# A change to a kernel

A Trainium2 kernel in Tile for eight cores. Each change is traced through the code before it is run; then its result is given, and at the end why.

## The inputs

From the reference program:

~~~python
D_MODEL = 1024
BATCH = 1
SEQ = 256
DEPTH = 2
HEAD_DIM = 64
N_GROUPS = 4
GROUP_WIDTH = D_MODEL // N_GROUPS
GROUP_HEADS = GROUP_WIDTH // HEAD_DIM
MIX_WIDTH = N_GROUPS * GROUP_WIDTH
IN_COLS = 9 * GROUP_WIDTH
MOBA_BLOCK = 256
MOBA_TOPK = 3
MOBA_QCHUNK = 16
DILATED_CFGS = ((128, 1), (512, 4), (2048, 16))
BAND = 128
CONV_WIDTH = 31
FFN_CONV_WIDTH = 3
D_FF = 2816
N_MEM = 256
ROPE_THETA = 10000.0
EPS = 1e-6
ATTN_SCALE = HEAD_DIM ** -0.5
kernel_name = 'hybrid_moba_dilated_conformer_block'
_drawn_inputs = setup_float32
def setup_float32(seed: int = 0) -> dict:
    key = jax.random.key(0)
    ks = jax.random.split(key, 24)
    f32 = jnp.float32
    def nrm(k, shape, scale):
        return jax.random.normal(k, shape, f32) * scale
    def gain(k, shape):
        return 1.0 + 0.02 * jax.random.normal(k, shape, f32)
    return {
        'x': nrm(ks[0], (BATCH, SEQ, D_MODEL), 1.0),
        'mem': nrm(ks[1], (BATCH, N_MEM, D_MODEL), 1.0),
        'norm_mix': gain(ks[2], (DEPTH, D_MODEL)),
        'w_in': nrm(ks[3], (DEPTH, D_MODEL, IN_COLS), D_MODEL ** -0.5),
        'q_norm_a': gain(ks[4], (DEPTH, HEAD_DIM)),
        'k_norm_a': gain(ks[5], (DEPTH, HEAD_DIM)),
        'q_norm_b': gain(ks[6], (DEPTH, HEAD_DIM)),
        'k_norm_b': gain(ks[7], (DEPTH, HEAD_DIM)),
        'q_norm_m': gain(ks[8], (DEPTH, HEAD_DIM)),
        'k_norm_m': gain(ks[9], (DEPTH, HEAD_DIM)),
        'mem_norm': gain(ks[10], (DEPTH, D_MODEL)),
        'w_mem_kv': nrm(ks[11], (DEPTH, D_MODEL, 2 * GROUP_WIDTH), D_MODEL ** -0.5),
        'conv_w': nrm(ks[12], (DEPTH, CONV_WIDTH, GROUP_WIDTH), CONV_WIDTH ** -0.5),
        'conv_b': nrm(ks[13], (DEPTH, GROUP_WIDTH), 0.02),
        'conv_ln_g': gain(ks[14], (DEPTH, GROUP_WIDTH)),
        'conv_ln_b': nrm(ks[15], (DEPTH, GROUP_WIDTH), 0.02),
        'w_conv_out': nrm(ks[16], (DEPTH, GROUP_WIDTH, GROUP_WIDTH), GROUP_WIDTH ** -0.5),
        'out_norm': gain(ks[17], (DEPTH, MIX_WIDTH)),
        'w_out': nrm(ks[18], (DEPTH, MIX_WIDTH, D_MODEL), MIX_WIDTH ** -0.5),
        'norm_ffn': gain(ks[19], (DEPTH, D_MODEL)),
        'w_up': nrm(ks[20], (DEPTH, D_MODEL, 2 * D_FF), D_MODEL ** -0.5),
        'ffn_conv_w': nrm(ks[21], (DEPTH, FFN_CONV_WIDTH, 2 * D_FF), FFN_CONV_WIDTH ** -0.5),
        'ffn_conv_b': nrm(ks[22], (DEPTH, 2 * D_FF), 0.02),
        'w_down': nrm(ks[23], (DEPTH, D_FF, D_MODEL), D_FF ** -0.5),
    }
def setup_float32(seed=0):
    import zlib
    import numpy as np
    out = dict(_drawn_inputs(seed))
    spreads = {}
    factors = {'q_norm_a': 7.508,
     'k_norm_a': 6.61,
     'q_norm_b': 7.186,
     'k_norm_b': 6.813,
     'q_norm_m': 5.41,
     'k_norm_m': 5.119,
     'mem_norm': 3.676,
     'conv_ln_g': 4.91,
     'conv_ln_b': 5.162,
     'out_norm': 2.747,
     'norm_ffn': 3.852,
     'ffn_conv_b': 3.697}
    for name, (base, spread) in spreads.items():
        noise = np.random.default_rng([zlib.crc32(name.encode()), seed]).standard_normal(out[name].shape)
        drawn = base * np.exp(spread * noise) if base else spread * noise
        out[name] = __import__('jax').numpy.asarray(drawn.astype(out[name].dtype))
    for name, factor in factors.items():
        out[name] = (out[name] * factor).astype(out[name].dtype)
    return out
def setup_inputs():
    return {k: jnp.asarray(v).astype(jnp.bfloat16) for k, v in setup_float32(0).items()}
~~~

## The kernel

This version passes the check below. Parts that the changes do not touch are left out, as marked.

~~~python
from contextlib import ExitStack
import numpy as np
import ml_dtypes
from concourse import mybir
import concourse.bass as bass
AF = mybir.ActivationFunctionType
ALU = mybir.AluOpType
AX = mybir.AxisListType
ET = mybir.EngineType
f32 = mybir.dt.float32
f16 = mybir.dt.float16
bf = mybir.dt.bfloat16
GROUPS = [list(range(8))]
EPS = 1e-6
NEG = -1e30
LNEXP = "natural_log_exp_and_others"
SILU = "silu_and_others"
GAINS = ("q_norm_a", "k_norm_a", "q_norm_b", "k_norm_b", "q_norm_m", "k_norm_m")
CLAMP = -43.0
DIAG = (16, 26)
def input_shard_spec():
    return {"mem": (None, ("core_a", "core_b", "hbm"), None)}
# ... lines 23 to 33 left out
    bias = []
# ... lines 35 to 44 left out
def kernel(tc, ins, outs):
    nc = tc.nc
    V, S, P, T, D = nc.vector, nc.scalar, nc.gpsimd, nc.tensor, nc.sync
# ... lines 48 to 59 left out
    def dma(out, in_, eng=None):
        i = (eng or D).dma_start(out=out, in_=in_)
        for g in gate[0] or ():
            tc.add_manual_dep(i.ins, g.ins.name, mybir.DependencyInfo(mybir.DependencyClass.Sync, mybir.DependencyReason.DATA), reason="order")
        return i
# ... lines 65 to 68 left out
    with tc.sbuf_pool(name="sb", bufs=1) as sb, tc.psum_pool(name="pp", bufs=1) as pp, \
            tc.manual_schedule(engines={ET.PE, ET.DVE, ET.Activation, ET.Pool}):
        cnt = [0]
        def ps(bank, shape, dt=f32):
            cnt[0] += 1
            n = int(np.prod(shape[1:]))
            t = pp.tile([128, 512 if dt == f32 else 1024], dt, name=f"bank{bank}_{cnt[0]}", tag=f"bank{bank}")
            v = t[0 : shape[0], 0:n]
            if len(shape) == 3:
                v = v.rearrange("p (a b) -> p a b", a=shape[1])
            elif len(shape) == 4:
                v = v.rearrange("p (a b c) -> p a b c", a=shape[1], b=shape[2])
            return v
        def st(shape, dt, name):
            cnt[0] += 1
            return sb.tile(shape, dt, name=f"{name}_{cnt[0]}")
        def sc(shape, dt, name, bufs=1):
            cnt[0] += 1
            return sb.tile(shape, dt, name=f"{name}_{cnt[0]}", tag=name, bufs=bufs)
        def bank_group():
            first = []
            def mm(out, lhsT, rhs, stop=False):
                i = T.matmul(out, lhsT, rhs, start=not first, stop=stop, skip_group_check=True)
                first.append(i)
                return i
            return mm
        def bc_mid(ap, k):
            return ap.unsqueeze(1).to_broadcast([ap.shape[0], k, ap.shape[1]])
        def bc_in(ap, n):
            return ap.unsqueeze(2).to_broadcast([ap.shape[0], ap.shape[1], n])
# ... lines 99 to 103 left out
        idh, cen0, cen1 = hcon[:, 0, :], hcon[:, 1, :], hcon[:, 2, :]
# ... lines 105 to 111 left out
        bias = st([128, 384], f32, "bias")
# ... lines 113 to 122 left out
        wdn = [st([128, 3, 1024], bf, f"wdn{l}") for l in range(2)]
        def load_self(l, parts=1, engs=(None, None)):
            n = 8 // parts
            for h in range(parts):
                for j in range(4):
                    src = (selfcol, selfcol + 256, memcol + 2048, selfcol + 512)[j]
                    dma(w4[l][:, n * h : n * h + n, 64 * j : 64 * j + 64],
                        ins["w_in"][l][128 * n * h : 128 * n * (h + 1), bass.ds(src, 64)].rearrange("(k p) c -> p k c", p=128), engs[h])
        def load_kv(l, js=range(2)):
            for j in js:
                dma(wkv[l][:, :, 64 * j : 64 * j + 64],
                    ins["w_mem_kv"][l][:, bass.ds(memcol + 256 * j, 64)].rearrange("(k p) c -> p k c", p=128))
        def load_conv(l, js=range(3), n=4):
            for j in js:
                if j == 2 and n == 4:
                    dma(wco[l][:], ins["w_conv_out"][l].rearrange("(k p) c -> p k c", p=128))
                    continue
                dma(wcv[l][:, n * j : n * j + n, :],
                    ins["w_in"][l][128 * n * j : 128 * n * (j + 1), 1536:2048].rearrange("(k p) c -> p k c", p=128))
        def load_out_conv(l):
            dma(woc[l][:], ins["w_out"][l][512:768, :].rearrange("(k p) c -> p k c", p=128))
        def load_out(l, part):
            w = ins["w_out"][l]
            if part == 0:
                dma(wo[l][0:64, 0:4, :], w[bass.ds(dyn * 64, 256), :].rearrange("(k p) c -> p k c", p=64))
            elif part == 1:
                dma(wo[l][:, 4:6, :], w[bass.ds(ndyn * 64, 256), :].rearrange("(k p) c -> p k c", p=128))
            else:
                dma(wo[l][64:128, 0:4, :], w[768:1024, :].rearrange("(k p) c -> p k c", p=64))
        def load_up(l, j, a=0, b=8):
            dma(wup[l][:, a:b, 352 * j : 352 * j + 352],
                ins["w_up"][l][128 * a : 128 * b, bass.ds(pid * 352 + 2816 * j, 352)].rearrange("(k p) c -> p k c", p=128))
        def load_fr():
            for gv, j in ((0, 0), (1, 0), (0, 1), (1, 1)):
                c = bass.ds(pid * 352 + 2816 * gv, 352)
                if j == 0:
                    dma(fr[3 * gv : 3 * gv + 3, :, :], ins["ffn_conv_w"][:, :, c].rearrange("l j c -> j l c"))
                else:
                    dma(fr[6 + gv : 7 + gv, :, :], ins["ffn_conv_b"][:, c].rearrange("(o l) c -> o l c", o=1))
        def load_down(l, parts=range(2)):
            if 0 in parts:
                dma(wdn[l][:, 0:2, :], ins["w_down"][l][bass.ds(pid * 352, 256), :].rearrange("(k p) c -> p k c", p=128))
            if 1 in parts:
                dma(wdn[l][0:96, 2, :], ins["w_down"][l][bass.ds(pid * 352 + 256, 96), :])
# ... lines 167 to 173 left out
        on = ins["out_norm"]
# ... lines 175 to 202 left out
        eps1, eps256 = eps[:, 0:1], eps[:, 1:2]
# ... lines 204 to 216 left out
        NP = 4
        KP = 8 // NP
# ... lines 219 to 228 left out
        def hview(key, i):
            t = hts[key][i]
            return t[:, :, 32:288] if key == "m" else t[:]
        def hk(key, k):
            return hview(key, k // KP)[:, k % KP, :]
        def warm(bank, n):
            p = ps(bank, [128, 4, 128])
            for _ in range(n):
                i = T.matmul(p, ones[:], bc_mid(ones[:], 4), start=True, stop=True)
            return i
        def rstd(out, src, bias_ap, scale=1.0):
            act(out, src, AF.Ln, bias=bias_ap, scale=scale)
            act(out, out, AF.Exp, scale=-0.5)
# ... lines 242 to 248 left out
        def scale_kv(l, eng):
            if eng is P:
                for h in range(2):
                    a = slice(4 * h, 4 * h + 4)
                    P.tensor_tensor(wks[l][:, a, :], wkv[l][:, a, :], bc_in(gmem[:, l, a], 128), ALU.mult)
            else:
                for k in range(8):
                    act(wks[l][:, k, :], wkv[l][:, k, :], AF.Copy, scale=gmem[:, l, k : k + 1])
# ... lines 257 to 262 left out
        def gather_mem():
            with tc.collective(replica_groups=GROUPS, shared_outs=[mhT[:]], sems=1) as cc:
                inc = cc.remote_dma_broadcast_einops(
                    mhT[:].rearrange("p k (R f) -> p k R f", R=8), mr[:], remote_sem=cc.sems[0], repeat="R p k f -> S p k R f")
                cc.wait_inc(cc.sems[0], inc, acquire=[mhT[:]])
        mcol0 = st([128, 2, 2], f32, "mcol0")
        def start_own():
            P.tensor_copy(idf[:], idb[:])
            p = ps(6, [128, 8, 32], bf)
            for k in range(8):
                T.transpose(p[:, k, :], xm[0:32, 128 * k : 128 * k + 128], idb[0:32, 0:32])
            S.copy(xT[:], p)
        def start_ms():
            V.tensor_scalar(mcol0[:, 1, :], ssx[:], 2.0 ** -18, None, ALU.mult)
            rstd(mcol0[:, 0, :], mcol0[:, 1, :], eps256)
        def start_msb():
            p = ps(4, [128, 256])
            for t in range(2):
                ids = st([128, 128], f16, f"ids{t}")
                V.tensor_scalar(ids[:], idb[:], mcol0[:, 0, t : t + 1], None, ALU.mult)
                T.matmul(p[:, 128 * t : 128 * t + 128], onesh[:], ids[:], start=True, stop=True)
            return p
        def end_msb(p):
            S.copy(msm[:, 1:9, 0:32], p.rearrange("p (a b) -> p a b", a=8))
# ... lines 287 to 291 left out
        def start_tabs():
            G = ps(7, [128, 4, 2, 64])
            for j in range(4):
                T.matmul(G[:, j, :, :], pick[:, j, :], gr[:], start=True, stop=True)
            def copies():
                S.copy(Gs[:], G)
                for l in range(2):
                    V.tensor_tensor(tabA[l][:, :, 2, :], bc_mid(Gs[:, 2, l, :], 2), bc_mid(Gs[:, 3, l, :], 2), ALU.mult)
            def tabs(l, G, ts=range(2)):
                eng = V if l == 0 else P
                sw = bass.AP(G.tensor, G.offset + 64 * l + 32, [list(G.ap[0]), [128, 2], [-32, 2], [1, 32]])
                for t in ts:
                    eng.tensor_tensor(tabA[l][:, t, 0:2, :], G[:, 0:2, l, :], bc_mid(csT[:, t, 0, :], 2), ALU.mult)
                    cs1 = csT[:, t, 1, :].rearrange("p (h d) -> p h d", h=2)
                    cs1 = cs1.unsqueeze(1).to_broadcast([128, 2, 2, 32])
                    eng.tensor_tensor(tabB[l][:, t, :, :].rearrange("p b (h d) -> p b h d", h=2), sw, cs1, ALU.mult)
            tabs_of.append(lambda l, ts=range(2): tabs(l, Gs[:], ts))
            copies()
        def start_cw():
            p = ps(4, [128, 2, 62], bf)
            for l in range(2):
                T.transpose(p[:, l, :], cw[:, l, :], idb[0:62, 0:62])
            V.tensor_copy(cvT[:, :, 22:84], p)
        def start_cva():
            p = ps(2, [128, 2, 14], bf)
            for l in range(2):
                T.transpose(p[:, l, :], cva[:, l, :], idb[0:14, 0:14])
            S.copy(cvT[:, :, 8:14], p[:, :, 8:14])
            act(cvT[:, :, 0:8], p[:, :, 0:8], AF.Copy, scale=1.0 / 16)
        def start_cvb():
            p = ps(0, [128, 2, 8], bf)
            for l in range(2):
                T.transpose(p[:, l, :], cvb[:, l, :], idb[0:8, 0:8])
            V.tensor_copy(cvT[:, :, 14:22], p)
        def start_fr():
            p2 = ps(1, [128, 2, 3, 8], bf)
            for l in range(2):
                for t in range(3):
                    w = min(128, 352 - 128 * t)
                    T.transpose(p2[0:w, l, t, :], fr[:, l, 128 * t : 128 * t + w], idb[0:8, 0:8])
            V.tensor_copy(fT[:, :, 0:2, :], p2[:, :, 0:2, :])
            return V.tensor_copy(fT[0:96, :, 2, :], p2[0:96, :, 2, :])
        dgc = [st([128, 2 * n, 128], f16, f"dgc{l}") for l, n in enumerate(DIAG)]
        def conv_diag(l, a, b, eng):
            eng.tensor_tensor(dgc[l][:, a:b, :], bc_mid(idb[:], b - a), bc_in(cvT[:, l, 22 + a : 22 + b], 128), ALU.mult)
        made = [0, 0]
        def diags(l, n):
            for _ in range(n):
                a, b = made[l], min(made[l] + 4, 2 * DIAG[l])
                if a < b:
                    conv_diag(l, a, b, P)
                made[l] = b
        def diags_v(l, n, eng=V):
            for _ in range(n):
                a, b = made[l], min(made[l] + 4, 2 * DIAG[l])
                for j in range(a, b):
                    if eng is S:
                        act(dgc[l][:, j, :], idb[:], AF.Copy, scale=cvT[:, l, 22 + j : 23 + j])
                        continue
                    V.tensor_scalar(dgc[l][:, j, :], idb[:], cvT[:, l, 22 + j : 23 + j], None, ALU.mult)
                made[l] = b
        for t in range(2):
            for k in range(8):
                T.transpose(xps[k % 2][:, k // 2, 128 * t : 128 * t + 128], xs[:, t, 128 * k : 128 * k + 128], idb[:])
            V.tensor_tensor_reduce(out=(junk, junk2)[t], in0=xs[:, t, :], in1=xs[:, t, :], scale=1.0, scalar=0.0,
                                   op0=ALU.mult, op1=ALU.add, accum_out=ssx[:, t : t + 1])
        gp0 = ps(7, [128, 2, 16], bf)
        for l in range(2):
            T.transpose(gp0[:, l, :], cvm[:, l, :], idb[0:16, 0:16])
        gmix = st([128, 2, 8], f32, "gmix")
        V.tensor_scalar(gmix[:], gp0[:, :, 0:8], 1.0 / 16, None, ALU.mult)
        gmem = st([128, 2, 8], f32, "gmem")
        V.tensor_copy(gmem[:], gp0[:, :, 8:16])
# ... lines 365 to 367 left out
        def x_out(k):
            V.tensor_scalar(hk("m", 2 * k), xps[0][:, k, :], gmix[:, 0, 2 * k : 2 * k + 1], None, ALU.mult)
            act(hk("m", 2 * k + 1), xps[1][:, k, :], AF.Copy, scale=gmix[:, 0, 2 * k + 1 : 2 * k + 2])
        x_out(0)
        raw = sc([128, 8, 32], bf, "rawm")
        V.tensor_copy(raw[:], xmT_p[:, :, 32:64])
        V.tensor_tensor(sq0[:], raw[:], raw[:], ALU.mult)
        warm(5, 2)
        mp0 = ps(5, [128, 32])
        for k in range(8):
            T.matmul(mp0, ones[:], sq0[:, k, :], start=(k == 0), stop=(k == 7))
        warm(3, 3)
        rm = st([128, 32], f32, "rm")
        x_out(1)
        rstd(rm[:], mp0, eps1)
        x_out(2)
        x_out(3)
# ... lines 385 to 394 left out
        C_FFN, C_ON, C_ONC, C_CB, C_LG, C_LB, C_CW = 0, 8, 14, 16, 18, 20, 22
        kmT = [st([64, 256], f16, f"kmT{l}") for l in range(2)]
        vmm = [None, None]
        def mem_steps(l, b0, b1):
            o = {}
            def proj_k():
                o["kt"] = ps(b0, [64, 2, 256])
                for k in range(8):
                    T.matmul(o["kt"][:, 0, :], wks[l][:, k, 0:64], mhT[:, k, :], start=(k == 0), stop=(k == 7))
            def proj_v():
                o["vp"] = ps(b1, [128, 2, 64])
                for t in range(2):
                    for k in range(8):
                        T.matmul(o["vp"][:, t, :], mhT[:, k, 128 * t : 128 * t + 128], wks[l][:, k, 64:128], start=(k == 0), stop=(k == 7))
            def squares():
                o["sq"] = sc([64, 256], bf, "ksq")
                act(o["sq"][:], o["kt"][:, 0, :], AF.Square)
            def sums():
                T.matmul(o["kt"][:, 1, :], ones[0:64, 0:64], o["sq"][:], start=True, stop=True)
            def stats():
                o["rs"] = sc([64, 256], f32, "krs")
                rstd(o["rs"][:], o["kt"][:, 1, :], eps1[0:64], 16.0)
            def copied():
                vmm[l] = sc([128, 2, 64], f16, "vm")
                S.copy(vmm[l][:], o["vp"])
            def scaled():
                V.tensor_tensor(kmT[l][:], o["kt"][:, 0, :], o["rs"][:], ALU.mult)
            return proj_k, proj_v, squares, sums, stats, copied, scaled
        def mix(l, x, extra=()):
            steps = list(extra)
            add = lambda t, f: steps.append((t, len(steps), f))
            o = {}
            def a_proj(t):
                if t == 0:
                    o["pq"] = [ps(2 + t, [128, 256]) for t in range(2)]
                for k in range(8):
                    T.matmul(o["pq"][t], hk("m", k)[:, 128 * t : 128 * t + 128], w4[l][:, k, :], start=(k == 0), stop=(k == 7))
            def a_ms():
                o["e"] = sc([128, 2], f32, "ae")
                if l == 0:
                    o["rv"] = mcol0[:, 0, :]
                    V.tensor_scalar(o["e"][:], mcol0[:, 1, :], EPS / 256, EPS, ALU.add, ALU.mult)
                else:
                    mc = sc([128, 2, 8], f32, "amc")
                    V.tensor_tensor(mc[:], msm[:, 1:9, 32:34].rearrange("p r a -> p a r"), bc_mid(own8, 2), ALU.mult)
                    mv = sc([128, 2, 2], f32, "amv")
                    V.tensor_reduce(mv[:], mc[:].rearrange("p a (t q) -> p a t q", t=2), AX.X, ALU.add)
                    V.tensor_scalar(o["e"][:], mv[:, 1, :], EPS / 256, EPS, ALU.add, ALU.mult)
                    o["rv"] = mv[:, 0, :]
            def a_ev(t):
                qf = o["qf", t] = sc([128, 4, 64], f16, f"qf{t}")
                S.copy(qf[:].rearrange("p a b -> p (a b)"), o["pq"][t])
                sq = o["sq", t] = sc([128, 3, 64], f32, f"asq{t}")
                act(sq[:], qf[:, 0:3, :], AF.Square)
            def a_rope(t):
                qf = o["qf", t]
                t1 = o["t1", t] = sc([128, 3, 64], f16, f"t1{t}")
                V.tensor_tensor(t1[:], qf[:, 0:3, :], tabA[l][:, t, :, :], ALU.mult)
                t2 = o["t2", t] = sc([128, 2, 64], f16, f"t2{t}")
                pa = qf[:, 0:2, :]
                swapped = bass.AP(pa.tensor, pa.offset + 32, [list(pa.ap[0]), [64, 2], [-32, 2], [1, 32]])
                V.tensor_tensor(t2[:].rearrange("p b (h d) -> p b h d", h=2), swapped,
                                tabB[l][:, t, :, :].rearrange("p b (h d) -> p b h d", h=2), ALU.mult)
            def a_red(t):
                ss = o["ss", t] = sc([128, 3], f32, f"ass{t}")
                V.tensor_reduce(ss[:], o["sq", t][:], AX.X, ALU.add)
                rstd(ss[:], ss[:], o["e"][:, t : t + 1], 1.0 / 64)
                V.tensor_tensor(o["t1", t][:, 0:2, :], o["t1", t][:, 0:2, :], o["t2", t][:], ALU.add)
            def a_qn(t):
                qn = o["qn", t] = sc([128, 3, 64], f16, f"qn{t}")
                V.tensor_tensor(qn[:], o["t1", t][:], bc_in(o["ss", t][:], 64), ALU.mult)
                o["tp", t] = ps(t, [64, 2, 128], f16)
                for j in range(2):
                    T.transpose(o["tp", t][:, j, :], qn[:, j, :], idh)
                if t == 0:
                    o["tm"] = ps(7, [64, 2, 128], f16)
                T.transpose(o["tm"][:, t, :], qn[:, 2, :], idh)
            def a_v():
                v = o["v"] = sc([128, 2, 128], f16, "v")
                for t in range(2):
                    dst = v[:, t, :].rearrange("p (a b) -> p a b", a=2)
                    src = bc_mid(o["qf", t][:, 3, :], 2)
                    if l == 0:
                        act(dst, src, AF.Copy, scale=o["rv"][:, t : t + 1])
                    else:
                        P.tensor_scalar(dst, src, o["rv"][:, t : t + 1], None, ALU.mult)
            def a_qkT(t):
                if t == 0:
                    o["qkT"] = sc([64, 2, 2, 128], f16, "qkT")
                    V.tensor_copy(o["qkT"][:, 0, :, :], o["tp", t])
                else:
                    V.tensor_copy(o["qkT"][:, 1, :, :], o["tp", t])
                    o["qmT"] = sc([64, 1, 128], f16, "qmT")
                    S.copy(o["qmT"][:], o["tm"][:, bass.ds(pid // 4, 1), :])
            def a_s0():
                for n, s in (("lg", [128, 384]), ("nm", [128, 3]), ("sm", [128, 3]), ("ars", [128, 3])):
                    o[n] = sc(s, f32, n)
                o["pr"] = sc([128, 640], f16, "pr")
                o["pT"] = sc([128, 5, 128], f16, "pT")
                o["lp", 0] = ps(2, [128, 128])
                T.matmul(o["lp", 0], o["qkT"][:, 0, 0, :], o["qkT"][:, 0, 1, :], start=True, stop=True)
            def a_s1():
                o["lp", 1] = ps(3, [128, 256])
                T.matmul(o["lp", 1].rearrange("p (a b) -> p a b", a=2), o["qkT"][:, 1, 0, :], o["qkT"][:, :, 1, :], start=True, stop=True)
            def a_s2():
                o["lp", 2] = ps(6, [128, 256])
                T.matmul(o["lp", 2], o["qmT"][:, 0, :], kmT[l][:], start=True, stop=True)
            RNG = ((0, 128), (128, 384), (384, 640))
            def a_max(i):
                a, b = RNG[i]
                lp = o["lp", i]
                if i < 2:
                    V.tensor_tensor_reduce(out=o["lg"][:, a:b], in0=lp, in1=bias[:, a:b], scale=-1.0, scalar=1e38,
                                           op0=ALU.add, op1=ALU.min, accum_out=o["nm"][:, i : i + 1])
                    act(o["pr"][:, a:b], o["lg"][:, a:b], AF.Exp, bias=o["nm"][:, i : i + 1], scale=-1.0, accum_out=o["sm"][:, i : i + 1])
                else:
                    o["nmi"] = V.tensor_reduce(o["nm"][:, 2:3], lp, AX.X, ALU.max, negate=True)
                    gate[0] = gate[0] if l == 0 else [o["nmi"]]
                    act(o["pr"][:, a:b], lp, AF.Exp, bias=o["nm"][:, 2:3], accum_out=o["sm"][:, 2:3])
            def a_pn(i):
                a, b = RNG[i]
                V.reciprocal(o["ars"][:, i : i + 1], o["sm"][:, i : i + 1])
                V.tensor_scalar(o["pr"][:, a:b], o["pr"][:, a:b], o["ars"][:, i : i + 1], None, ALU.mult)
                n = (b - a) // 128
                o["pt", i] = ps((0, 1, 7)[i], [128, n, 128], f16)
                for j in range(n):
                    T.transpose(o["pt", i][:, j, :], o["pr"][:, a + 128 * j : a + 128 * j + 128], idh)
            def a_pT(i):
                a, b = (0, 1, 3)[i], (1, 3, 5)[i]
                if i == 1:
                    V.tensor_copy(o["pT"][:, a:b, :], o["pt", i])
                else:
                    S.copy(o["pT"][:, a:b, :], o["pt", i])
            def a_pv(i):
                v, pT = o["v"], o["pT"]
                if i == 0:
                    o["po"] = ps(2, [128, 256])
                    T.matmul(o["po"][:, 0:128], v[:, 0, :], pT[:, 0, :], start=True, stop=True)
                elif i == 1:
                    T.matmul(o["po"][:, 128:256], v[:, 0, :], pT[:, 1, :], start=True, stop=False)
                    T.matmul(o["po"][:, 128:256], v[:, 1, :], pT[:, 2, :], start=False, stop=True)
                elif i == 3:
                    po = o["po"].rearrange("p (a b) -> p a b", a=8)
                    gate[0] = [S.copy(snd[:], po) if l == 0 else V.tensor_copy(snd[:], po)]
                else:
                    pm = ps(6, [128, 128])
                    for j in range(2):
                        T.matmul(pm[64:128, :], vmm[l][:, j, :], pT[:, 3 + j, :], start=(j == 0), stop=(j == 1), tile_position=(0, 64))
                    gate[0].append(S.copy(snd[64:128, bass.ds(dyn, 4), :], pm[64:128, :].rearrange("p (a b) -> p a b", a=4)))
            def a_send():
                rcv = o["rcv"] = sc([128, 8, 32], f16, "rcv")
                with tc.collective(replica_groups=GROUPS, shared_outs=[rcv[:]], sems=1) as cc:
                    inc = cc.remote_dma_broadcast_einops(rcv[:], snd[:], remote_sem=cc.sems[0], rearrange="R p S f -> S p R f")
                    cc.wait_inc(cc.sems[0], inc, acquire=[rcv[:]])
            def c_win(i):
                if i == 0:
                    o["win"] = sc([128, 8, 64], f16, "win")
                    o["rw"] = sc([128, 64], f16, "rw")
                    (V if l == 0 else P).tensor_copy(o["rw"][:].rearrange("p (a b) -> p a b", a=2), msm[:, bass.ds(pid, 2), 0:32])
                for q in range(i * NP // 2, (i + 1) * NP // 2):
                    (V if l == 0 or q >= 2 else P).tensor_tensor(o["win"][:, KP * q : KP * q + KP, :], hts["m"][q][:, :, bass.ds(pid * 32, 64)], bc_mid(o["rw"][:], KP), ALU.mult)
            def c_proj(i):
                if i == 0:
                    o["cp"] = ps(4, [128, 4, 64])
                    o["cmm"] = bank_group()
                for k in range(4 * i, 4 * i + 4):
                    for c in range(4):
                        o["cmm"](o["cp"][:, c, :], wcv[l][:, k, 128 * c : 128 * c + 128], o["win"][:, k, :], stop=(k == 7))
            def c_gate():
                g = o["g"] = sc([128, 2, 64], f32, "cg")
                V.tensor_scalar(g[:], o["cp"][:, 2:4, :], CLAMP, None, ALU.max)
            def sigmoid(g):
                first = act(g, g, AF.Exp, scale=-1.0)
                act(g, g, AF.Ln, bias=1.0)
                act(g, g, AF.Exp, scale=-1.0)
                return [first]
            def c_sig(i):
                g = o["g"][:]
                if i == 0:
                    act(g, g, AF.Exp, scale=-1.0)
                elif i == 1:
                    act(g, g, AF.Ln, bias=1.0)
                else:
                    act(g, g, AF.Exp, scale=-1.0)
            def c_u():
                u = o["u"] = sc([128, 2, 64], f16, "cu")
                V.tensor_tensor(u[:], o["cp"][:, 0:2, :], o["g"][:], ALU.mult)
                o["cz"] = ps(5, [128, 512])
                o["czmm"] = bank_group()
            def c_prod(h):
                j0, j1 = DIAG[l], 31
                if h == 0:
                    o["prod"] = sc([128, 2 * (j1 - j0), 32], f16, "prod")
                prod, ua = o["prod"], o["u"][:]
                for a, b in (((j0, (j0 + j1) // 2), ((j0 + j1) // 2, j1))[h],):
                    src = bass.AP(ua.tensor, ua.offset + 2 + a, [list(ua.ap[0]), [1, b - a], [64, 2], [1, 32]])
                    taps = cvT[:, l, C_CW + 2 * a : C_CW + 2 * b].rearrange("p (j t) -> p j t", t=2).unsqueeze(3).to_broadcast([128, b - a, 2, 32])
                    dst = prod[:, 2 * (a - j0) : 2 * (b - j0), :].rearrange("p (j t) r -> p j t r", t=2)
                    (V if l == 0 else P).tensor_tensor(dst, src, taps, ALU.mult)
            def c_diag(j0, j1):
                for j in range(j0, j1):
                    for t in range(2):
                        o["czmm"](z(32 * t, 1), dgc[l][:, 2 * j + t, :], o["u"][:, t, 2 + j : 34 + j], stop=(j == 30))
            def c_sum():
                for j in range(31 - DIAG[l]):
                    o["czmm"](o["cz"][:, 0:64], idh, o["prod"][:, 2 * j : 2 * j + 2, :], stop=(j == 30 - DIAG[l]))
            def z(a, n):
                r = o["cz"][:, a : a + 32 * n]
                return r.rearrange("p (t r) -> p t r", t=n) if n > 1 else r
            def c_y0():
                y = sc([128, 2, 32], f16, "cy")
                V.tensor_tensor(y[:], z(0, 2), bc_in(cvT[:, l, C_CB : C_CB + 2], 32), ALU.add)
                for a in range(2):
                    for b in range(2):
                        T.matmul(z(64, 2)[:, a, :], cen1 if a == b else cen0, y[:, b, :], start=(b == 0), stop=(b == 1))
            def c_y1():
                ysq = sc([128, 2, 32], bf, "cysq")
                act(ysq[:], z(64, 2), AF.Square)
                yg = o["yg"] = sc([128, 2, 32], f32, "cyg")
                V.tensor_tensor(yg[:], z(64, 2), bc_in(cvT[:, l, C_LG : C_LG + 2], 32), ALU.mult)
                o["ysq"] = ysq
            def c_vp():
                ysq = o["ysq"]
                vp = ps(0, [128, 32])
                for t in range(2):
                    T.matmul(vp, on256[:], ysq[:, t, :], start=(t == 0), stop=(t == 1))
                o["cr"] = sc([128, 32], f32, "crs")
                rstd(o["cr"][:], vp, eps1)
            def c_ln():
                y = o["y2"] = sc([128, 2, 32], f32, "cy2")
                e = o["e2"] = sc([128, 2, 32], f32, "ce2")
                V.tensor_tensor(y[:], o["yg"][:], bc_mid(o["cr"][:], 2), ALU.mult)
                for t in range(2):
                    V.tensor_scalar(e[:, t, :], y[:, t, :], cvT[:, l, C_LB + t : C_LB + t + 1], CLAMP, ALU.add, ALU.max)
                act(e[:], e[:], AF.Exp, scale=-1.0)
                act(e[:], e[:], AF.Ln, bias=1.0)
            def c_sg():
                y, e = o["y2"], o["e2"]
                V.tensor_tensor(y[:], y[:], bc_in(cvT[:, l, C_LB : C_LB + 2], 32), ALU.add)
                act(e[:], e[:], AF.Exp, scale=-1.0)
            def c_out():
                s = sc([128, 2, 32], f16, "cs")
                V.tensor_tensor(s[:], o["y2"][:], o["e2"][:], ALU.mult)
                for c in range(2):
                    for k in range(2):
                        T.matmul(z(160, 2)[:, c, :], wco[l][:, k, 128 * c : 128 * c + 128], s[:, k, :], start=(k == 0), stop=(k == 1))
            def c_cosq():
                osq = o["cosq"] = sc([128, 2, 32], bf, "cosq")
                act(osq[:], z(160, 2), AF.Square)
            def c_cog():
                og = o["cog"] = sc([128, 2, 32], f16, "cog")
                V.tensor_tensor(og[:], z(160, 2), bc_in(cvT[:, l, C_ONC : C_ONC + 2], 32), ALU.mult)
            def c_gp():
                gp = ps(1, [128, 32])
                for t in range(2):
                    T.matmul(gp, on256[:], o["cosq"][:, t, :], start=(t == 0), stop=(t == 1))
                o["cr2"] = sc([128, 32], f32, "crs2")
                rstd(o["cr2"][:], gp, eps1)
            def c_mm():
                cn = sc([128, 2, 32], f16, "cn")
                V.tensor_tensor(cn[:], o["cog"][:], bc_mid(o["cr2"][:], 2), ALU.mult)
                for h in range(2):
                    for c in range(2):
                        for d in range(4):
                            e = 4 * h + d
                            o["wmm"][h](o["wp"][h][:, d, :], woc[l][:, c, 128 * e : 128 * e + 128], cn[:, c, :], stop=(c == 1))
            def p_sq():
                rcv = o["rcv"]
                parts = [(slice(0, 128), slice(0, 4), rcv[:, bass.ds(dyn, 4), :])]
                nd = rcv[:, bass.ds(ndyn, 4), :].rearrange("p (i two) r -> p two i r", two=2)
                parts += [(slice(64 * h, 64 * h + 64), slice(4, 6), nd[64 * h : 64 * h + 64, h]) for h in range(2)]
                sq = sc([128, 6, 32], bf, "rsq")
# ... lines 667 to 676 left out
                o["gp"] = gp
            def p_rs():
                o["rs"] = sc([128, 2, 32], f32, "ors")
                act(o["rs"][:], o["gp"], AF.Ln, bias=eps1)
            def p_re():
                act(o["rs"][:], o["rs"][:], AF.Exp, scale=-0.5)
            def p_mx():
                rs, og = o["rs"], o["og"]
                mx = o["mx"] = sc([128, 6, 32], f16, "mx")
                V.tensor_tensor(mx[:, 0:4, :], og[:, 0:4, :], bc_mid(rs[:, 0, :], 4), ALU.mult)
                V.tensor_tensor(mx[:, 4:6, :], og[:, 4:6, :], bc_mid(rs[:, 1, :], 2), ALU.mult)
            def p_mm():
                o["wp"] = [ps(b, [128, 4, 32]) for b in (3, 4)]
                o["wmm"] = [bank_group() for _ in range(2)]
            def p_half(h, rs):
                    mx = o["mx"]
                    for r in rs:
                        for d in range(4):
                            e = 4 * h + d
                            o["wmm"][h](o["wp"][h][:, d, :], wo[l][:, r, 128 * e : 128 * e + 128], mx[:, r, :])
            both = [
                (0.0, lambda: a_proj(0)), (0.73, lambda: a_proj(1)), (1.35, lambda: a_ev(0)), (1.92, a_ms),
                (1.8, lambda: a_ev(1)), (1.9, lambda: a_rope(0)), (2.2, lambda: a_red(0)),
                (2.4, lambda: a_rope(1)), (2.45, lambda: a_red(1)), (2.5, lambda: a_qn(0)), (2.6, lambda: a_qn(1)), (2.61, lambda: a_qkT(0)), (2.62, a_s0),
                (2.9, lambda: a_qkT(1)),
            ]
            early = [
                (1.38, lambda: warm(5, 3)), (2.57, a_v), (2.8, lambda: a_max(0)), (2.82, lambda: c_win(0)), (2.83, lambda: c_win(1)), (3.8, a_s1),
                (3.95, lambda: c_proj(0)), (3.96, a_s2), (4.0, lambda: a_max(1)), (4.01, lambda: c_proj(1)),
                (4.02, lambda: a_pn(0)), (4.05, lambda: a_max(2)), (4.055, c_gate), (4.057, lambda: c_sig(0)), (4.06, lambda: a_pT(0)), (4.1, lambda: a_pn(1)),
                (4.22, lambda: c_sig(1)), (4.23, lambda: c_sig(2)), (4.24, lambda: a_pn(2)),
                (4.3, lambda: a_pT(1)), (4.31, lambda: a_pv(0)), (4.32, lambda: a_pT(2)), (4.33, lambda: a_pv(1)), (4.45, c_u),
                (4.455, lambda: c_prod(0)), (4.456, lambda: a_pv(3)), (4.457, lambda: c_diag(0, 4)), (4.458, lambda: a_pv(2)), (4.459, lambda: c_prod(1)), (4.46, lambda: c_diag(4, DIAG[0])),
                (4.8, a_send), (4.95, c_sum), (5.0, c_y0), (5.02, c_y1), (5.03, c_vp), (5.05, p_sq), (5.15, p_rs), (5.16, p_re), (5.4, c_ln), (5.41, c_sg), (5.5, p_mx),
                (5.7, p_mm), (5.71, lambda: p_half(0, range(6))), (5.75, c_out), (5.755, c_cosq), (5.76, lambda: p_half(1, range(6))), (5.8, c_cog), (7.25, c_gp), (7.26, lambda: warm(2, 2)), (7.5, c_mm),
            ]
            late = [
                (1.45, lambda: c_win(0)), (1.93, lambda: c_win(1)), (1.5, lambda: c_proj(0)), (1.94, lambda: c_proj(1)), (1.95, a_v),
                (2.49, lambda: warm(5, 2)), (2.51, c_gate), (2.511, lambda: c_sig(0)), (2.615, lambda: c_sig(1)), (2.616, lambda: c_sig(2)),
                (2.95, a_s1), (3.0, lambda: a_max(0)), (3.2, c_u), (3.205, lambda: c_prod(0)), (3.206, lambda: c_prod(1)), (3.4, a_s2), (3.5, lambda: a_max(1)), (3.6, lambda: a_max(2)),
                (3.86, lambda: c_diag(0, 12)), (3.9, lambda: a_pn(0)), (3.92, lambda: c_diag(12, 26)), (4.15, lambda: a_pT(0)),
                (4.4, lambda: a_pn(1)), (4.41, c_sum), (4.42, lambda: a_pn(2)), (4.43, lambda: a_pv(0)), (4.45, lambda: a_pT(1)), (4.46, lambda: a_pv(1)),
                (4.5, c_y0), (4.6, lambda: a_pT(2)),
                (4.705, lambda: a_pv(3)), (4.71, c_y1), (4.8, lambda: a_pv(2)), (4.85, a_send), (4.9, c_vp), (5.0, c_ln), (6.0, p_sq), (6.05, lambda: warm(2, 1)), (6.1, p_rs), (6.11, c_sg), (6.12, p_re),
                (6.15, c_out), (6.155, lambda: warm(2, 1)), (6.16, c_cosq), (6.2, p_mx), (6.25, c_cog), (6.3, p_mm), (6.305, c_gp), (6.31, lambda: p_half(0, range(6))),
                (6.8, lambda: p_half(1, range(6))), (7.3, c_mm),
            ]
            for t, f in both + (early if l == 0 else late):
                add(t, f)
            for _, _, f in sorted(steps, key=lambda s: (s[0], s[1])):
                f()
            return o["wp"], x
        def gather_outs(key):
            return [t[:] for t in hts[key]] + [(msm if key == "m" else msf)[:]]
        opened = []
        def all_gather(key, h, mo):
# ... lines 733 to 740 left out
            with stack:
# ... lines 742 to 749 left out
                for i in range(NP + 1):
                    cc.wait_inc(sems[i], inc[i], acquire=[outs_[i]])
        def residual(x, delta, g, key, *between):
            xn = sc([128, 8, 32], f32, "xn", 2)
            sq = sc([128, 8, 32], bf, "nsq")
            h = [sc([128, KP, 32], f16, "h", 2 * NP) for _ in range(NP)]
            for i in range(2):
                a = slice(4 * i, 4 * i + 4)
                V.tensor_tensor(xn[:, a, :], x[:, a, :], delta[i], ALU.add)
                for q in range(i * NP // 2, (i + 1) * NP // 2):
                    b = slice(KP * q, KP * q + KP)
                    V.tensor_tensor(h[q][:], xn[:, b, :], bc_in(g[:, b], 32), ALU.mult)
                act(sq[:, a, :], xn[:, a, :], AF.Square)
            if between:
                between[0]()
                between[1]()
            else:
                warm(5, 3)
            p = ps(6, [128, 32])
            for k in range(8):
                T.matmul(p, ones18[:], sq[:, k, :], start=(k == 0), stop=(k == 7))
            if between:
                between[2]()
            mo = sc([128, 34], f32, "mo", 2)
            act(mo[:, 0:32], p, AF.Ln, bias=eps256)
            gate[0] = [act(mo[:, 0:32], mo[:, 0:32], AF.Exp, scale=-0.5)]
            if key == "m":
                jk = sc([128, 2, 32], f32, "jk")
                for a, src in ((1, p), (0, mo[:, 0:32])):
                    gate[0].append(V.tensor_tensor_reduce(out=jk[:, a, :], in0=src, in1=own32, scale=1.0, scalar=0.0,
                                                          op0=ALU.mult, op1=ALU.add, accum_out=mo[:, 32 + a : 33 + a]))
            all_gather(key, h, mo)
            return xn[:]
        def prep_diag(l, t):
            w = min(128, 352 - 128 * t)
            src = fT[0:w, l, t, 3:6].unsqueeze(2).to_broadcast([w, 3, w])
            P.tensor_tensor(dg[l][0:w, :, 0:w], bc_mid(idb[0:w, 0:w], 3), src, ALU.mult)
        def ffn(l, in_up, in_wait, in_conv=lambda: None):
            W = [min(128, 352 - 128 * t) for t in range(3)]
            ups, cps, hs = {}, {}, {}
            def up(i, q):
                t, gv = divmod(i, 2)
                w = W[t]
                if q == 0:
                    ups[i] = ps({0: 0, 1: 1, 2: 2, 4: 3, 3: 0, 5: 1}[i], [128, 256])
                c0 = 352 * gv + 128 * t
                for k in range(KP * q, KP * q + KP):
                    m = T.matmul(ups[i][0:w, :], wup[l][:, k, c0 : c0 + w], hk("f", k), start=(k == 0), stop=(k == 7))
                return m
            def evac(i):
                w = W[i // 2]
                V.tensor_tensor(ub[i][0:w, 2:258], ups[i][0:w, :], msf[0:w, :], ALU.mult)
            def conv(i):
                t = i // 2
                w = W[t]
                cps[i] = ps(2, [128, 256])
                for j in range(3):
                    T.matmul(cps[i][0:w, :], dg[l][0:w, j, 0:w], ub[i][0:w, j : j + 256], start=(j == 0), stop=(j == 2))
            def silu(i):
                t = i // 2
                hs["a", t] = sc([128, 256], f16, f"fa{t}")
                act(hs["a", t][0 : W[t], :], hs["y", i][0 : W[t], :], AF.Silu)
            def gate_val(t):
                    i, w = 2 * t + 1, W[t]
                    hs[t] = sc([128, 256], bf, f"fh{t}")
                    V.scalar_tensor_tensor(hs[t][0:w, :], cps[i][0:w, :], fT[0:w, l, t, 7:8], hs["a", t][0:w, :], ALU.add, ALU.mult)
# ... lines 816 to 847 left out
            def glu(t):
                hs[t] = sc([128, 256], bf, f"fh{t}")
                V.tensor_tensor(hs[t][0 : W[t], :], hs["y", 2 * t + 1][0 : W[t], :], hs["a", t][0 : W[t], :], ALU.mult)
# ... lines 851 to 863 left out
            def whole(i):
                for q in range(NP):
                    up(i, q)
# ... lines 867 to 890 left out
            def down(t, b):
                w = W[t]
                for kk in range(2):
                    d0 = 128 * (2 * b + kk)
                    mms[b](acc[b][:, kk, :], wdn[l][0:w, t, d0 : d0 + 128], hs[t][0:w, :], stop=(t == 2))
# ... lines 896 to 904 left out
            part = [sc([128, 8, 8 // n, 32], bf, f"part{l}{i}") for i in range(n)]
            rcv = [sc([128, 8, 8 // n, 32], bf, f"prc{l}{i}") for i in range(n)]
            for group in (((1, 0), (1, 1), (2, 0)), ((2, 1),), ((1, 2), (2, 2)), ((1, 3), (2, 3))):
                for t, b in group:
# ... lines 909 to 917 left out
            stack = ExitStack()
            cc = stack.enter_context(tc.collective(replica_groups=GROUPS, shared_outs=[t[:] for t in rcv] + more, sems=n + len(more)))
            inc = []
            for i in range(n):
                inc.append(cc.remote_dma_broadcast_einops(rcv[i][:], part[i][:], remote_sem=cc.sems[i], rearrange="R p S k f -> S p R k f"))
            for i in range(n):
                cc.wait_inc(cc.sems[i], inc[i], acquire=[rcv[i][:]])
            if l == 0:
                opened.append((stack, cc, cc.sems[n:]))
            else:
                stack.close()
            in_wait()
            return rcv
        def summed(rcv):
            out = []
            for i in range(2):
                p = ps(i, [128, 4, 32])
                mm = bank_group()
                for b in range(2):
                    for r in range(8):
                        mm(p[:, 2 * b : 2 * b + 2, :], idb[:], rcv[2 * i + b][:, r, :, :], stop=(r == 7))
                out.append(p)
            return out
        msb = []
        mk, mv, mq, mu, mt, mc, ms_ = mem_steps(0, 6, 5)
        dg = [None, None]
        def diag(l):
            dg[l] = st([128, 3, 128], bf, f"dg{l}")
            prep_diag(l, 2)
        extra = [
            (0.55, 22, lambda: diags(0, 12)),
            (1.95, 0, lambda: msb.append(start_msb())),
            (2.46, 4, mk),
            (2.56, 2, lambda: end_msb(msb[0])),
            (2.565, 6, mq),
            (2.63, 6, mu),
            (2.64, 6, mt),
            (3.0, 5, mv),
            (3.82, 8, ms_),
            (3.9, 7, mc),
            (4.47, 9, start_cvb),
            (5.035, 9, start_cva),
# ... lines 960 to 966 left out
            (5.45, 12, start_own),
            (5.81, 20, lambda: diags_v(1, 1)),
            (7.8, 15, lambda: diags(1, 2)),
        ]
        wp, x = mix(0, xT[:], extra)
        x = residual(x, wp, cvT[:, 0, C_FFN : C_FFN + 8], "f")
        def in_up0():
            load_down(0)
            load_kv(1)
            load_self(1)
            load_conv(1, (0,))
        start_fr()
        diag(0)
        diags(1, 1)
        diags_v(1, 3)
        mk, mv, mq, mu, mt, mc, ms_ = mem_steps(1, 4, 6)
        def mem_in_wait():
            warm(3, 2)
            diags_v(1, 1, S)
            diags_v(1, 1)
        def mq_v():
            mq()
            diags_v(1, 1)
        rcv = ffn(0, in_up0, mem_in_wait, lambda: scale_kv(1, P))
        load_conv(1, (2,), 2)
        x = residual(x, summed(rcv), gmix[:, 1, :], "m", mk, mq_v, mu)
        mt()
        ms_()
        load_conv(1, (3,), 2)
        load_conv(1, (2,))
        load_out_conv(1)
        diags(1, 1)
        load_out(1, 0)
        load_out(1, 1)
        load_out(1, 2)
        def half_up():
            load_up(1, 0, 0, 4)
        def rest_up():
            load_up(1, 0, 4, 8)
            load_up(1, 1)
        wp, x = mix(1, x, [(1.49, 0, mv), (2.91, 0, mc), (6.05, 3, lambda: diag(1)), (3.65, 20, half_up), (4.86, 0, rest_up)])
        x = residual(x, wp, cvT[:, 1, C_FFN : C_FFN + 8], "f")
        tot = []
        def turn_x():
            for i in range(4):
                p = ps(i, [128, 2, 128])
                h = slice(32 * i, 32 * i + 32)
                for b in range(2):
                    T.matmul(p[h, b, :], x[:, 2 * i + b, :], idf[:], start=(b == 0), stop=False, skip_group_check=True, tile_position=(0, 32 * i))
                tot.append(p)
        rcv = ffn(1, lambda: load_down(1), turn_x)
        full = [xs[32 * i : 32 * i + 32, :, :].rearrange("p a (b c) -> p (a b) c", c=256) for i in range(4)]
        xo = st([128, 2, 128], bf, "xo")
        for i in range(4):
            s2 = sc([128, 4, 2, 32], bf, f"s2{i}")
            V.tensor_tensor(s2[:], rcv[i][:, 0:4, :, :], rcv[i][:, 4:8, :, :], ALU.add)
            n = 4
            if i:
# ... lines 1025 to 1042 left out
~~~

## The check

Each version is built for the chip and then run in the instruction-level simulator with its race detector on. The run must end, and the outputs must be finite and agree with the reference within bounds. A version can fail by a data race, a semaphore race, a deadlock, NaN or inf, wrong values, a read of memory that it has not written, or a refusal by the build. The simulator fills memory that was never written with NaN and refuses most reads of bytes that still belong to an earlier tile. Tile gives a tile its slot at its first write; tiles of one tag take their slots in the order in which the code first writes them, while other ready work may be reordered; a deadlock over slots is found when the kernel is built. The race detector takes semaphore waits and drains, with what follows from them, as order. Queue order serves between TensorE's matmuls and transposes, except in the row-tile case below; on another engine it does not order a compute instruction's write after an earlier compute instruction's read, whatever the distance. It also counts as data races, when nothing orders them, two engines on one PSUM bank and 32-partition quadrant, reads included; two matmuls from different row tiles of one tiling mode into one bank and quadrant; and two Pool instructions in which different Q7 cores both read or both write the same 16 partitions, the cores being counted from each operand's start partition. A wait on an engine's compute instruction covers its earlier compute instructions. Most reads of SBUF or PSUM bytes last written under another tensor's name are refused, padding included.

## Change 1, to the kernel above

~~~diff
--- before.py
+++ after.py
@@ -413,21 +413,25 @@
                 T.matmul(o["kt"][:, 1, :], ones[0:64, 0:64], o["sq"][:], start=True, stop=True)
             def stats():
                 o["rs"] = sc([64, 256], f32, "krs")
-                rstd(o["rs"][:], o["kt"][:, 1, :], eps1[0:64], 16.0)
+                act(o["rs"][:], o["kt"][:, 1, :], AF.Ln, bias=eps1[0:64], scale=16.0)
+                if l == 0:
+                    stats2()
+            def stats2():
+                act(o["rs"][:], o["rs"][:], AF.Exp, scale=-0.5)
             def copied():
                 vmm[l] = sc([128, 2, 64], f16, "vm")
                 S.copy(vmm[l][:], o["vp"])
             def scaled():
                 V.tensor_tensor(kmT[l][:], o["kt"][:, 0, :], o["rs"][:], ALU.mult)
-            return proj_k, proj_v, squares, sums, stats, copied, scaled
+            return proj_k, proj_v, squares, sums, stats, copied, scaled, stats2
         def mix(l, x, extra=()):
             steps = list(extra)
             add = lambda t, f: steps.append((t, len(steps), f))
             o = {}
-            def a_proj(t):
-                if t == 0:
+            def a_proj(t, ks=range(8)):
+                if t == 0 and 0 in ks:
                     o["pq"] = [ps(2 + t, [128, 256]) for t in range(2)]
-                for k in range(8):
+                for k in ks:
                     T.matmul(o["pq"][t], hk("m", k)[:, 128 * t : 128 * t + 128], w4[l][:, k, :], start=(k == 0), stop=(k == 7))
             def a_ms():
                 o["e"] = sc([128, 2], f32, "ae")
@@ -595,9 +599,11 @@
                 for j in range(j0, j1):
                     for t in range(2):
                         o["czmm"](z(32 * t, 1), dgc[l][:, 2 * j + t, :], o["u"][:, t, 2 + j : 34 + j], stop=(j == 30))
-            def c_sum():
-                for j in range(31 - DIAG[l]):
-                    o["czmm"](o["cz"][:, 0:64], idh, o["prod"][:, 2 * j : 2 * j + 2, :], stop=(j == 30 - DIAG[l]))
+            def c_sum(h=(0, 1)):
+                n = 31 - DIAG[l]
+                m = (DIAG[l] + 31) // 2 - DIAG[l]
+                for j in range(0 if 0 in h else m, n if 1 in h else m):
+                    o["czmm"](o["cz"][:, 0:64], idh, o["prod"][:, 2 * j : 2 * j + 2, :], stop=(j == n - 1))
             def z(a, n):
                 r = o["cz"][:, a : a + 32 * n]
                 return r.rearrange("p (t r) -> p t r", t=n) if n > 1 else r
@@ -695,7 +701,7 @@
                             e = 4 * h + d
                             o["wmm"][h](o["wp"][h][:, d, :], wo[l][:, r, 128 * e : 128 * e + 128], mx[:, r, :])
             both = [
-                (0.0, lambda: a_proj(0)), (0.73, lambda: a_proj(1)), (1.35, lambda: a_ev(0)), (1.92, a_ms),
+                (0.0, lambda: a_proj(0, range(4))), (0.02, lambda: a_proj(0, range(4, 8))), (0.73, lambda: a_proj(1)), (1.35, lambda: a_ev(0)), (1.92, a_ms),
                 (1.8, lambda: a_ev(1)), (1.9, lambda: a_rope(0)), (2.2, lambda: a_red(0)),
                 (2.4, lambda: a_rope(1)), (2.45, lambda: a_red(1)), (2.5, lambda: a_qn(0)), (2.6, lambda: a_qn(1)), (2.61, lambda: a_qkT(0)), (2.62, a_s0),
                 (2.9, lambda: a_qkT(1)),
@@ -707,8 +713,8 @@
                 (4.22, lambda: c_sig(1)), (4.23, lambda: c_sig(2)), (4.24, lambda: a_pn(2)),
                 (4.3, lambda: a_pT(1)), (4.31, lambda: a_pv(0)), (4.32, lambda: a_pT(2)), (4.33, lambda: a_pv(1)), (4.45, c_u),
                 (4.455, lambda: c_prod(0)), (4.456, lambda: a_pv(3)), (4.457, lambda: c_diag(0, 4)), (4.458, lambda: a_pv(2)), (4.459, lambda: c_prod(1)), (4.46, lambda: c_diag(4, DIAG[0])),
-                (4.8, a_send), (4.95, c_sum), (5.0, c_y0), (5.02, c_y1), (5.03, c_vp), (5.05, p_sq), (5.15, p_rs), (5.16, p_re), (5.4, c_ln), (5.41, c_sg), (5.5, p_mx),
-                (5.7, p_mm), (5.71, lambda: p_half(0, range(6))), (5.75, c_out), (5.755, c_cosq), (5.76, lambda: p_half(1, range(6))), (5.8, c_cog), (7.25, c_gp), (7.26, lambda: warm(2, 2)), (7.5, c_mm),
+                (4.461, lambda: c_sum((0,))), (4.8, a_send), (4.95, lambda: c_sum((1,))), (5.0, c_y0), (5.02, c_y1), (5.03, c_vp), (5.05, p_sq), (5.15, p_rs), (5.16, p_re), (5.4, c_ln), (5.41, c_sg), (5.5, p_mx),
+                (5.7, p_mm), (5.71, lambda: p_half(0, range(6))), (5.75, c_out), (5.755, c_cosq), (5.76, lambda: p_half(1, range(4))), (5.8, c_cog), (5.81, c_gp), (5.82, lambda: p_half(1, (4, 5))), (7.26, lambda: warm(2, 2)), (7.5, c_mm),
             ]
             late = [
                 (1.45, lambda: c_win(0)), (1.93, lambda: c_win(1)), (1.5, lambda: c_proj(0)), (1.94, lambda: c_proj(1)), (1.95, a_v),
@@ -939,7 +945,7 @@
                 out.append(p)
             return out
         msb = []
-        mk, mv, mq, mu, mt, mc, ms_ = mem_steps(0, 6, 5)
+        mk, mv, mq, mu, mt, mc, ms_, mt2 = mem_steps(0, 6, 5)
         dg = [None, None]
         def diag(l):
             dg[l] = st([128, 3, 128], bf, f"dg{l}")
@@ -979,7 +985,7 @@
         diag(0)
         diags(1, 1)
         diags_v(1, 3)
-        mk, mv, mq, mu, mt, mc, ms_ = mem_steps(1, 4, 6)
+        mk, mv, mq, mu, mt, mc, ms_, mt2 = mem_steps(1, 4, 6)
         def mem_in_wait():
             warm(3, 2)
             diags_v(1, 1, S)
@@ -989,9 +995,7 @@
             diags_v(1, 1)
         rcv = ffn(0, in_up0, mem_in_wait, lambda: scale_kv(1, P))
         load_conv(1, (2,), 2)
-        x = residual(x, summed(rcv), gmix[:, 1, :], "m", mk, mq_v, mu)
-        mt()
-        ms_()
+        x = residual(x, summed(rcv), gmix[:, 1, :], "m", mk, mq_v, lambda: None)
         load_conv(1, (3,), 2)
         load_conv(1, (2,))
         load_out_conv(1)
@@ -1004,7 +1008,7 @@
         def rest_up():
             load_up(1, 0, 4, 8)
             load_up(1, 1)
-        wp, x = mix(1, x, [(1.49, 0, mv), (2.91, 0, mc), (6.05, 3, lambda: diag(1)), (3.65, 20, half_up), (4.86, 0, rest_up)])
+        wp, x = mix(1, x, [(0.01, 0, mu), (0.03, 0, mt), (1.36, 0, mt2), (2.625, 0, ms_), (1.49, 0, mv), (2.91, 0, mc), (6.05, 3, lambda: diag(1)), (3.65, 20, half_up), (4.86, 0, rest_up)])
         x = residual(x, wp, cvT[:, 1, C_FFN : C_FFN + 8], "f")
         tot = []
         def turn_x():
~~~

### Trace

1. The hunks in order.
 - `mem_steps`: `stats` becomes a Ln, with the Exp split into `stats2`. For `l == 0`, `stats` still calls `stats2` itself. Tile `krs`, bank `b0`. The return grows to eight items.
 - `a_proj(t, ks)`: the eight k steps may be issued in parts. Banks 2 and 3.
 - `c_sum(h)`: the tap sum may be issued in halves. `prod`, `cz` in bank 5.
 - `both`: `a_proj(0)` is split at 0.0 and 0.02.
 - `early`: `c_sum((0,))` at 4.461 and `c_sum((1,))` at 4.95; `p_half(1, range(4))` at 5.76, `c_gp` moved from 7.25 to 5.81, `p_half(1, (4, 5))` at 5.82. Banks 5, 4, 1.
 - Both unpackings gain `mt2`.
 - `residual(..., "m", mk, mq_v, lambda: None)`: `mu` leaves the residual, and the calls `mt()` and `ms_()` after it go.
 - `mix(1, ...)`: extras `mu` 0.01, `mt` 0.03, `mt2` 1.36, `ms_` 2.625. Bank 4 tile `kt`.

2. The `stats` split. For l=0: Ln with `bias=eps1[0:64], scale=16.0`, then `stats2` does the Exp with scale -0.5. This is the body of `rstd`: `act(out, src, AF.Ln, ...)`, `act(out, out, AF.Exp, scale=-0.5)`. For l=1 the Exp is `mt2` at 1.36, before `ms_` at 2.625 reads `o["rs"]`. `stats` refers to `stats2`, which is defined later in the same scope but before any call. Values are equal.

3. `a_proj(0, range(4))`: `0 in ks` holds, so both `pq` tiles are named. k=0 has start, k=3 has neither flag. The second part takes k=4..7, with `0 in ks` false and stop at k=7. In layer 1, `mu` at 0.01 stands between: its matmul with `start=True` goes to bank 4, while `pq[0]` is in bank 2. The PSUM page of the Trainium skill says that a first matmul clears bits only over its own bank and the quadrants written, so the group in bank 2 is untouched. `a_proj(1)` uses the default eight.

4. `c_sum` in layer 0: DIAG[0]=16, n=15, m=(47)//2-16=7. `(0,)` gives range(0, 7); `(1,)` gives range(7, 15); stop at j=14. `c_prod(0)` writes taps 16..22, `prod` rows 0..13, which are j=0..6. At 4.461 those rows were written at 4.455, and `c_diag` at 4.457 and 4.46 has already opened the `czmm` group. The same `mm` list is used, so no second start arises. Layer 1: `c_sum` is called without arguments, 0..4 with n=5, m=2. This agrees with the earlier loop.

5. The `p_half`/`c_gp` move. `p_half(1, range(4))` then `(4, 5)` adds r=0..5 through the same `wmm[1]`, whose start falls on r=0, d=0; the later matmuls carry none and `c_mm` follows at 7.5. `c_gp` needs `cosq` from `c_cosq` at 5.755. It takes `ps(1)`, writes it and reads it by `rstd` at once, so `gp` frees soon. The previous printed bank 1 users of layer 0 (`pt` 1, read at 4.3 by `a_pT(1)`) are done by then. `crs2` is first written here and read in `c_mm`. Some extras between 5.035 and 5.45 are left out, but they come ahead of 5.81 in the list. This hunk closes.

6. The new place of `mu`, `mt`, `mt2`, `ms_`. `mem_steps(1, 4, 6)` gives b0=4, so `mk` does `o["kt"] = ps(b0, [64, 2, 256])` with tag `bank4`. The pool is `bufs=1`, so that tag has one slot. Accesses to `kt` in code order:
 - `mk` in the residual writes `kt[:, 0, :]`, the first write, which takes the slot.
 - `mq` reads `kt[:, 0, :]` by the Square on ScalarE.
 - `mu` at 0.01 writes `kt[:, 1, :]`.
 - `mt` at 0.03 reads `kt[:, 1, :]`.
 - `ms_` at 2.625 reads `kt[:, 0, :]` on VectorE, the last access.
 Before the change the last access was `ms_()` ahead of `mix(1, ...)`. Question: does another `bank4` tile want the slot before 2.625?

7. `late` has `(1.5, lambda: c_proj(0))`, and `c_proj(0)` does `o["cp"] = ps(4, [128, 4, 64])` and writes it at once with `o["cmm"](o["cp"][:, c, :], ...)`. The steps are sorted by `(s[0], s[1])`, so 1.5 comes before 2.625. The name is new (`bank4_N`), the tag the same, one slot. The first matmul of `c_proj(0)` must therefore wait for the release of `kt`, and that release depends on all accessors of `kt`, `ms_` included.

8. Can `ms_` run while TensorE stands at that matmul? Order of work on VectorE from the sorted list around it: `a_rope`, `a_red`, `a_qn(0)` at 2.5, `c_gate` at 2.51, `a_qn(1)` at 2.6, `a_qkT(0)` at 2.61, then `ms_` at 2.625. `c_gate` is `V.tensor_scalar(g[:], o["cp"][:, 2:4, :], CLAMP, ...)`: it reads `cp`, so it needs `c_proj(0)` and `c_proj(1)`. `a_qkT(0)` reads `tp` of `a_qn(0)`, whose transposes stand on TensorE after `c_proj(0)` at 1.5. Both VectorE instructions come ahead of `ms_`.

9. The cycle: `c_proj(0)` on TensorE waits for the slot of `bank4`; the slot waits for `ms_`; `ms_` is behind `c_gate` on VectorE; `c_gate` waits for `cp` from `c_proj`. A second cycle goes through `a_qkT(0)` and the transposes. Does anything break it by reordering? The block is opened with `tc.manual_schedule(engines={ET.PE, ET.DVE, ET.Activation, ET.Pool})`, which names both engines of the cycle, and the whole step list with its times is written to fix the order on them. `ms_` has its inputs by 1.36, so only a schedule that moved it ahead of `c_gate` would escape; the manual list does not put it there.

10. Could the bank be something else in layer 1? `cp` is `ps(4, ...)` for both layers with no condition on `l`. Layer 0 has `kt` in bank 6 (`mem_steps(0, 6, 5)`), and its `ms_` at 3.82 precedes `a_s2` at 3.96, the next printed `ps(6)`. So the cycle is particular to layer 1. Bank 6 of layer 1: `vp` is written at 1.49 by `mv` and read by `mc` at 2.91, ahead of `a_s2` at 3.4, so that slot closes.

11. Remaining places: `between[2]()` is now a no-op, so it adds no matmul behind those of `p` in bank 6. `ksq` and `krs` have one use per layer and stay live in order. `kmT[1]` is written at 2.625 and first read by `a_s2` at 3.4, which would be in order if the run got that far.

12. Weighing: arithmetic, groups and shapes hold. One fault is left, and the listed order makes it certain: bank 4 is wanted by `cp` at 1.5 while `kt` is read as late as 2.625 behind a reader of `cp`. Such a cycle over slots is found when the kernel is built. The forecast is a deadlock; the residual doubt is whether `ms_` could be moved ahead of `c_gate` despite the manual schedule.

Verdict before the run: it deadlocks (chance of passing: 4 in 100).

### Result

The version deadlocked.

~~~text
concourse.bass_interp.DeadlockException: Deadlock detected!
Tile bank4_229_1174 (needed by I-1175, InstMatmult from kernel.py::91) is waiting for a slot of tag 'bank4' of pool 'pp' (bufs=1); all of that tag's slots are held by bank4_216_1079.
If the tiles on a line above must be live at the same time, raise bufs= for their tag or give some of them another tag.
Core 0, ins I-1176, InstMatmult from kernel.py::91 deadlocked waiting for instruction I-1175, InstMatmult from kernel.py::91 to start in instruction I-1176
Core 0, ins I-1177, InstMatmult from kernel.py::91 deadlocked waiting for instruction I-1176, InstMatmult from kernel.py::91 to start in instruction I-1177
Core 0, ins I-1179, InstMatmult from kernel.py::91 deadlocked waiting for instruction I-1175, InstMatmult from concourse/kernels/
~~~

## Trying a fix

Steps 7 to 9 found it. Counting names from `kt` in `mk` as `bank4_216` makes `cp` of `c_proj(0)` `bank4_229`, needed by I-1175. The fault is extra `ms_` at 2.625; at 1.4 it follows `mt2` and precedes both `c_proj(0)` and `c_gate`. The message is cut after I-1179.

~~~diff
--- before.py
+++ after.py
@@ -1009,5 +1009,5 @@
             load_up(1, 0, 4, 8)
             load_up(1, 1)
-        wp, x = mix(1, x, [(0.01, 0, mu), (0.03, 0, mt), (1.36, 0, mt2), (2.625, 0, ms_), (1.49, 0, mv), (2.91, 0, mc), (6.05, 3, lambda: diag(1)), (3.65, 20, half_up), (4.86, 0, rest_up)])
+        wp, x = mix(1, x, [(0.01, 0, mu), (0.03, 0, mt), (1.36, 0, mt2), (1.4, 0, ms_), (1.49, 0, mv), (2.91, 0, mc), (6.05, 3, lambda: diag(1)), (3.65, 20, half_up), (4.86, 0, rest_up)])
         x = residual(x, wp, cvT[:, 1, C_FFN : C_FFN + 8], "f")
         tot = []
~~~

At 1.4 `ms_` waits only for `mk`, `mu` and `mt2`, all issued earlier, so `kt` releases bank 4 before `c_proj(0)` needs it. No tile or byte is added, and `kmT[1]` is still written before `a_s2` at 3.4. The layer 0 splits and the earlier `c_gp` in bank 1 look ordered. The remaining doubt is a second fault in left-out lines, which the build deadlock would have hidden. Chance of passing: 90 in 100.

The patched version passed the check.

The run confirms that `kt` leaves bank 4 in time. The patch cures the fault; it was not run on a chip. It gives up only the late slot of `ms_`: the VectorE part of `c_win` now queues behind it. The forecast's "waits only for `mk`, `mu` and `mt2`" is too narrow: `mt2` queues on ScalarE behind `a_ev(0)`, which needs `a_proj(0)`. The other hunks were tested only together, and no other place needs mending.

## Why change 1 failed

The deciding rule is that a tag with one slot gives it to the next tile only after the holder's last access; it stands in the code's `bufs=1` and in the message. Before the change `mt()` and `ms_()` ran ahead of `mix(1, ...)`, so `kt` was finished before `c_proj(0)` asked for its bank.

On a chip. The build stops while the instructions are being ordered, so no program exists and nothing reaches a chip.

The trace in hindsight. The forecast was right, and steps 6 to 9 decided it.

The result settles the doubt in step 12: `ms_` was not moved ahead of `c_gate`. Step 5 rested partly on left-out extras between 5.035 and 5.45; the patched version keeps that hunk and passed.

To carry over. When a step that last reads a PSUM tile is moved later in a manually ordered list, look for every tile of the same one-slot tag first written before its new time, and ask whether the moved step waits, through its own inputs or through an instruction ahead of it on its engine, for that first write or for anything queued behind it.
